# A change to a kernel

A Trainium2 kernel in Tile for eight cores. Each change is traced through the code before it is run; then its result is given, and at the end why.

## The inputs

From the reference program:

~~~python
D_MODEL = 1024
BATCH = 1
SEQ = 512
DEPTH = 2
GRID_W = 64
CTX_LEN = 256
HEAD_DIM = D_MODEL // 16
MLSTM_HEADS = 4
MLSTM_W = MLSTM_HEADS * HEAD_DIM
DIFF_HEADS = 4
DIFF_DV = 2 * HEAD_DIM
DIFF_W = DIFF_HEADS * DIFF_DV
GQA_HEADS = 4
GQA_KV_HEADS = 2
GQA_W = GQA_HEADS * HEAD_DIM
D_MIX = MLSTM_W + DIFF_W + GQA_W
MLSTM_CONV_W = 5
MLSTM_CHUNK = 64
Q_BLOCK = 128
ROPE_THETA = 10000.0
D_FF = (8 * D_MODEL + 3 * 256 - 1) // (3 * 256) * 256
ALPHA = (2 * DEPTH) ** 0.25
BETA = (8 * DEPTH) ** -0.25
LN_EPS = 1e-5
SPLIT_SIZES = (MLSTM_W, MLSTM_W, MLSTM_W, MLSTM_W, 4 * MLSTM_HEADS,
               2 * DIFF_HEADS * HEAD_DIM, 2 * DIFF_HEADS * HEAD_DIM, DIFF_W,
               GQA_W, GQA_KV_HEADS * HEAD_DIM, GQA_KV_HEADS * HEAD_DIM)
IN_COLS = sum(SPLIT_SIZES)
kernel_name = 'hybrid_mlstm_diffattn_gqa_dit_block'
_drawn_inputs = setup_float32
def setup_float32(seed: int = 0) -> dict:
    key = jax.random.key(0)
    ks = jax.random.split(key, 24)
    nrm = lambda k, shape, s: s * jax.random.normal(k, shape, jnp.float32)
    gate_i = nrm(ks[9], (DEPTH, 2 * MLSTM_HEADS), 0.1)
    gate_f = jnp.tile(jnp.linspace(3.0, 6.0, MLSTM_HEADS, dtype=jnp.float32), 2) + nrm(ks[10], (DEPTH, 2 * MLSTM_HEADS), 0.1)
    return {
        'x': nrm(ks[0], (BATCH, SEQ, D_MODEL), 1.0),
        'c': nrm(ks[1], (BATCH, D_MODEL), 1.0),
        'ctx': nrm(ks[2], (BATCH, CTX_LEN, D_MODEL), 1.0),
        'c_ctx': nrm(ks[3], (D_MODEL,), 1.0),
        'w_ada': nrm(ks[4], (DEPTH, D_MODEL, 6 * D_MODEL), 0.5 * D_MODEL ** -0.5),
        'b_ada': nrm(ks[5], (DEPTH, 6 * D_MODEL), 0.01),
        'w_in': nrm(ks[6], (DEPTH, D_MODEL, IN_COLS), D_MODEL ** -0.5),
        'mlstm_conv_w': nrm(ks[7], (DEPTH, MLSTM_CONV_W, 2 * MLSTM_W), MLSTM_CONV_W ** -0.5),
        'mlstm_conv_b': nrm(ks[8], (DEPTH, 2 * MLSTM_W), 0.01),
        'mlstm_gate_b': jnp.concatenate([gate_i, gate_f], axis=-1),
        'mlstm_norm_g': 1.0 + nrm(ks[11], (DEPTH, MLSTM_W), 0.1),
        'diff_lambda': nrm(ks[12], (DEPTH, 4, HEAD_DIM), 0.1),
        'diff_norm_g': 1.0 + nrm(ks[13], (DEPTH, DIFF_DV), 0.1),
        'gqa_q_norm_g': 1.0 + nrm(ks[14], (DEPTH, HEAD_DIM), 0.1),
        'gqa_k_norm_g': 1.0 + nrm(ks[15], (DEPTH, HEAD_DIM), 0.1),
        'w_out': nrm(ks[16], (DEPTH, D_MIX, D_MODEL), BETA * D_MIX ** -0.5),
        'ln1_g': 1.0 + nrm(ks[17], (DEPTH, D_MODEL), 0.1),
        'ln1_b': nrm(ks[18], (DEPTH, D_MODEL), 0.01),
        'w_ffn_in': nrm(ks[19], (DEPTH, D_MODEL, 2 * D_FF), D_MODEL ** -0.5),
        'w_ffn_out': nrm(ks[20], (DEPTH, D_FF, D_MODEL), BETA * D_FF ** -0.5),
        'ln2_g': 1.0 + nrm(ks[21], (DEPTH, D_MODEL), 0.1),
        'ln2_b': nrm(ks[22], (DEPTH, D_MODEL), 0.01),
    }
def setup_float32(seed=0):
    import zlib
    import numpy as np
    out = dict(_drawn_inputs(seed))
    spreads = {}
    factors = {'ctx': 2.847,
     'b_ada': 8.0,
     'mlstm_conv_w': 3.388,
     'mlstm_conv_b': 200.0,
     'mlstm_norm_g': 8.0,
     'diff_lambda': 8.0,
     'diff_norm_g': 6.99,
     'gqa_q_norm_g': 8.0,
     'gqa_k_norm_g': 8.0,
     'ln1_b': 4.065,
     'ln2_b': 3.876}
    for name, (base, spread) in spreads.items():
        noise = np.random.default_rng([zlib.crc32(name.encode()), seed]).standard_normal(out[name].shape)
        drawn = base * np.exp(spread * noise) if base else spread * noise
        out[name] = __import__('jax').numpy.asarray(drawn.astype(out[name].dtype))
    for name, factor in factors.items():
        out[name] = (out[name] * factor).astype(out[name].dtype)
    return out
def setup_inputs():
    return {k: jnp.asarray(v).astype(jnp.bfloat16) for k, v in setup_float32(0).items()}
~~~

## The kernel

This version passes the check below. Parts that the changes do not touch are left out, as marked.

~~~python
import math
import numpy as np
import ml_dtypes
import concourse.bass as bass
from concourse import mybir
AF = mybir.ActivationFunctionType
ALU = mybir.AluOpType
AX = mybir.AxisListType
BF = mybir.dt.bfloat16
F32 = mybir.dt.float32
G8 = [list(range(8))]
D = 1024
KT = 8
DFF = 2816
HID = DFF // 8
EPS = 1e-5
ALPHA = 4 ** 0.25
LN_SET = "natural_log_exp_and_others"
O_MQ, O_MK, O_MV, O_MO, O_MG = 0, 256, 512, 768, 1024
O_DQ, O_DK, O_DV = 1040, 1552, 2064
O_GQ, O_GK, O_GV = 2576, 2832, 2960
C_VM, C_VD, C_VG, C_GT = 0, 65, 194, 259
N_V = 259
N_VG = 275
def input_shard_spec():
    return {}
def _rope():
    t = np.arange(512)
    inv = 10000.0 ** (-np.arange(16, dtype=np.float64) / 16)
    ar = (t // 64)[:, None] * inv
    ac = (t % 64)[:, None] * inv
    ang = np.concatenate([ar, ar, ac, ac], axis=-1)
    return np.cos(ang).T, np.sin(ang).T
# ... lines 34 to 50 left out
    cb = np.concatenate(
        [ident, rot, tri_f, tri_b, np.ones((128, 128)), np.full((128, 128), 1.0 / D), cos2, sin2, ones_v], axis=1
    )
# ... lines 54 to 77 left out
def kernel(tc, ins, outs):
    nc = tc.nc
    cb_np, cp_np, cf_np, oh_np = _tables()
    cb_d, cp_d = nc.inline_tensor(cb_np, name="cb_tab"), nc.inline_tensor(cp_np, name="cp_tab")
# ... lines 82 to 86 left out
    with ExitStack() as es:
# ... lines 88 to 91 left out
        sm = es.enter_context(tc.sbuf_pool(name="sm", bufs=2))
        psA = es.enter_context(tc.psum_pool(name="psA", bufs=2))
        psB = es.enter_context(tc.psum_pool(name="psB", bufs=4))
        def pa(shape=(128, 1024), dt=F32):
            return psA.tile([128, 1024], F32, name="pa", tag="pa")
        def pb(shape=None):
            return psB.tile([128, 512], F32, name="pb", tag="pb")
# ... lines 99 to 101 left out
        ld = nc.sync.dma_start
# ... lines 103 to 105 left out
        def phase(name):
            if cur[0] is not None:
                cur[0].__exit__(None, None, None)
            ins_ = nc.cur_bb.bb.instructions
            prev = [i.name for i in ins_[seen[0]:] if i.engine == mybir.EngineType.Activation]
            pre = nc.scalar.preload_act_table_set(name)
            for p in prev:
                tc.add_manual_dep(pre.ins, p, mybir.DependencyInfo(mybir.DependencyClass.NoSync, mybir.DependencyReason.DATA), reason="act table order")
            seen[0] = len(nc.cur_bb.bb.instructions)
            cur[0] = tc.issue_after(pre.ins)
            cur[0].__enter__()
        def gate(dst, src):
            nc.gpsimd.tensor_copy(out=dst, in_=src)
        prA = cst.tile([28, 128], BF, name="prA")
        ld(out=prA[0:8, :], in_=ins["c"][0].rearrange("(k p) -> k p", p=128))
        ld(out=prA[8:16, :], in_=ins["c_ctx"][:].rearrange("(k p) -> k p", p=128))
        cb = cst.tile([128, cb_np.shape[1]], BF, name="cb")
        ld(out=cb[:, 0:128], in_=cb_d[:, 0:128])
        xtok = sb.tile([96, D], BF, name="xtok", tag="t3c")
        ld(out=xtok[0:64, :], in_=ins["x"][0].rearrange("(j i b) d -> j b i d", j=4, b=2)[bass.ds(sp_h, 1), bass.ds(sp_b, 1)].rearrange("a b i d -> (a b i) d"))
        ld(out=xtok[64:96, :], in_=ins["ctx"][0].rearrange("(j i b) d -> j b i d", j=4, b=2)[bass.ds(sp_h, 1), bass.ds(sp_b, 1)].rearrange("a b i d -> (a b i) d"))
        wada = wp.tile([128, 2, KT, 768], BF, name="wada", tag="wfo")
        def load_ada(l, parts):
            w = ins["w_ada"][l].rearrange("(k p) c -> p k c", p=128)
            for k0 in range(0, KT, KT // parts):
                ld(out=wada[:, l, k0:k0 + KT // parts, :], in_=w[:, k0:k0 + KT // parts, bass.ds(768 * sp, 768)])
# ... lines 132 to 134 left out
        cosK, sinK, onesV = cb[:, 768:1280], cb[:, 1280:1792], cb[:, 1792:1792 + N_V]
        def load_in(l, after=None, mid=None):
            w = ins["w_in"][l].rearrange("(k p) c -> p k c", p=128)
            t = {}
            big = wp.tile([128, KT * 851], BF, name="win", tag="wio")
            pos = [0]
            def carve(n):
                v = big[:, pos[0]:pos[0] + KT * n].rearrange("p (k c) -> p k c", k=KT)
                pos[0] += KT * n
                return v
            t["F1"] = carve(128)
            if l == 1:
                gate(t["F1"][0:1, 0, 0:1], after)
            ld(out=t["F1"][:, :, 0:64], in_=w[:, :, bass.ds(O_MQ + 64 * sp_h, 64)])
            ld(out=t["F1"][:, :, 64:128], in_=w[:, :, bass.ds(O_MK + 64 * sp_h, 64)])
            t["Q2"] = carve(128)
            ld(out=t["Q2"][:, :, 0:64], in_=w[:, :, bass.ds(O_GQ + 64 * sp_h, 64)])
            ld(out=t["Q2"][:, :, 64:128], in_=w[:, :, bass.ds(O_MO + 64 * sp_h, 64)])
            t["V"] = carve(N_VG)
            for c in (C_VM + 64, C_VD + 128, C_VG + 64):
                dve.memset(t["V"][:, :, c:c + 1], 0.0)
            ld(out=t["V"][:, :, C_VM:C_VM + 64], in_=w[:, :, bass.ds(O_MV + 64 * sp_h, 64)])
            ld(out=t["V"][:, :, C_VD:C_VD + 128], in_=w[:, :, bass.ds(O_DV + 128 * sp_h, 128)])
            ld(out=t["V"][:, :, C_VG:C_VG + 64], in_=w[:, :, bass.ds(O_GV + 64 * sp_kv, 64)])
            ld(out=t["V"][:, :, C_GT:C_GT + 16], in_=w[:, :, O_MG:O_MG + 16])
            t["F3"] = carve(64)
            if l == 0:
                gate(t["F3"][0:1, 0, 0:1], after)
            ld(out=t["F3"], in_=w[:, :, bass.ds(O_GK + 64 * sp_kv, 64)])
            t["F2"] = carve(128)
            ld(out=t["F2"], in_=w[:, :, bass.ds(O_DK + 128 * sp_h, 128)])
            t["Q1"] = carve(128)
            ld(out=t["Q1"], in_=w[:, :, bass.ds(O_DQ + 128 * sp_h, 128)])
            if mid is not None:
                mid()
            return t
        prm = cst.tile([128, 128], BF, name="prm")
# ... lines 172 to 174 left out
        ld(out=prm[64:74, :].rearrange("r (a c) -> r a c", a=2),
           in_=ins["mlstm_conv_w"][:].rearrange("l k (a h c) -> (l k) a h c", a=2, h=4)[:, :, bass.ds(sp_h, 1), :].rearrange("r a h c -> r a (h c)"))
        ld(out=prm[74:76, :].rearrange("r (a c) -> r a c", a=2),
           in_=ins["mlstm_conv_b"][:].rearrange("l (a h c) -> l a h c", a=2, h=4)[:, :, bass.ds(sp_h, 1), :].rearrange("r a h c -> r a (h c)"))
        ld(out=prm[76:78, 0:64], in_=ins["mlstm_norm_g"][:, bass.ds(64 * sp_h, 64)])
        ld(out=prm[78:80, 0:64], in_=ins["gqa_q_norm_g"][:])
        ld(out=prm[80:82, 0:64], in_=ins["gqa_k_norm_g"][:])
        gbt = cst.tile([128, 2, 16], BF, name="gbt")
        onehot = cst.tile([128, 4], F32, name="onehot")
        ld(out=gbt[:].rearrange("p a b -> p (a b)"), in_=ins["mlstm_gate_b"][:].rearrange("a b -> (a b)").partition_broadcast(128))
        ld(out=onehot[:], in_=oh_d[bass.ds(sp_h, 1)].rearrange("a p c -> (a p) c"))
        prm2 = cst.tile([64, 128], BF, name="prm2")
        def load_ln():
            for i, n in enumerate(("ln1_g", "ln1_b", "ln2_g", "ln2_b")):
                ld(out=prm2[16 * i:16 * i + 16, :], in_=ins[n][:].rearrange("l (k p) -> (l k) p", p=128))
        gx = xp.tile([128, 6144], BF, name="gx", tag="gbuf")
        def load_out(l, after=None):
            t = wp.tile([128, 4, 2, D], BF, name="wo", tag="wo")
            w = ins["w_out"][l]
            if after is not None:
                gate(t[0:1, 0, 0, 0:1], after)
            for hh in range(4):
                ld(out=t[0:64, hh, 0, :], in_=w[64 * hh:64 * hh + 64, :])
                ld(out=t[64:128, hh, 0, :], in_=w[256 + 128 * hh:256 + 128 * hh + 64, :])
                ld(out=t[0:64, hh, 1, :], in_=w[256 + 128 * hh + 64:256 + 128 * hh + 128, :])
                ld(out=t[64:128, hh, 1, :], in_=w[768 + 64 * hh:768 + 64 * hh + 64, :])
            return t
        def load_ffn_in(l):
            t = wp.tile([128, KT, 2, HID], BF, name="wfi", tag="wio")
            w = ins["w_ffn_in"][l].rearrange("(k p) (g c) -> p k g c", p=128, g=2)
            for g in range(2):
                ld(out=t[:, :, g, :], in_=w[:, :, g, bass.ds(HID * sp, HID)])
            return t
        def load_ffn_out(l, after=None):
            t = wp.tile([128, 8, 3, D], BF, name="wfo", tag="wfo")
            w = ins["w_ffn_out"][l]
            if after is not None:
                gate(t[0:1, 0, 0, 0:1], after)
            for r in range(8):
                ld(out=t[:, r, 0:2, :], in_=w[HID * r:HID * r + 256, :].rearrange("(t p) d -> p t d", p=128))
                ld(out=t[0:96, r, 2, :], in_=w[HID * r + 256:HID * r + 352, :])
            return t
        xres = xp.tile([128, KT, 96], F32, name="xres", bufs=2)
        xoL = xp.tile([128, KT, 64], BF, name="xoL")
        xoC = xp.tile([128, KT, 32], BF, name="xoC")
        csb = cst.tile([128, KT, 2], BF, name="csb")
        bada = cst.tile([128, 12], F32, name="bada")
        cpz = psB.tile([128, 16], BF, name="cpz", tag="pb")
        nc.tensor.transpose(cpz[:], prA[0:16, :], identb[0:16, 0:16])
        act(out=csb[:], in_=cpz[:].rearrange("p (w k) -> p k w", w=2), func=AF.Silu)
        tp = psB.tile([128, KT, 96], BF, name="tpx", tag="pb")
# ... lines 226 to 230 left out
        bpz = psB.tile([128, 28], BF, name="bpz", tag="pb")
        nc.tensor.transpose(bpz[:], prA[:], identb[0:28, 0:28])
        dve.tensor_copy(out=bada[:], in_=bpz[:, 16:28])
        def gather(dst, src):
            with tc.collective(replica_groups=G8, shared_outs=[dst[:]], sems=1) as cc:
                n = cc.remote_dma_broadcast_einops(dst[:], src, remote_sem=cc.sems[0], repeat="R p f -> S p R f")
                cc.wait_inc(cc.sems[0], n, acquire=[dst[:]])
        def a2a(dst, src):
            with tc.collective(replica_groups=G8, shared_outs=[dst[:]], sems=1) as cc:
                n = cc.remote_dma_broadcast_einops(dst[:], src[:], remote_sem=cc.sems[0], rearrange="R p S f -> S p R f")
                cc.wait_inc(cc.sems[0], n, acquire=[dst[:]])
        gxL = gx[:, 0:4096].rearrange("p (r f) -> p r f", r=8)
        gxC = gx[:, 4096:6144].rearrange("p (r f) -> p r f", r=8)
        modm = [cst.tile([128, 6, 2], F32, name=f"modm{l}") for l in range(2)]
        modt = [cst.tile([128, 8, 12], F32, name=f"modt{l}") for l in range(2)]
        def ada(l):
            mp = pb()
            for i in range(6):
                for k in range(KT):
                    mm(mp[:, 2 * i:2 * i + 2], lhsT=wada[:, l, k, 128 * i:128 * i + 128], rhs=csb[:, k, :], start=(k == 0), stop=(k == KT - 1))
            dve.tensor_tensor(out=modm[l][:], in0=mp[:, 0:12].rearrange("p (a b) -> p a b", b=2),
                              in1=bada[:, 6 * l:6 * l + 6].unsqueeze(2).to_broadcast([128, 6, 2]), op=ALU.add)
            gather(modt[l], modm[l][:].rearrange("p a b -> p (a b)"))
        gather(gxL, xoL[:].rearrange("p k t -> p (k t)"))
        ada(0)
        gather(gxC, xoC[:].rearrange("p k t -> p (k t)"))
        def mod(l, m, which):
            return modt[l][:].rearrange("p r (i w) -> p (r i) w", w=2)[:, 8 * m:8 * m + 8, which]
        win = [load_in(0, gx[0:1, 4096:4097], load_ln)]
        ld(out=cb[:, 128:], in_=cb_d[:, 128:])
        cf = cst.tile([128, cf_np.shape[1]], F32, name="cf")
        ld(out=cf[:], in_=cf_d[:])
        identf, selm = cf[:, 0:128], cf[0:97, 128:130]
        negsel = [cf[0:97, 130:258], cf[0:97, 258:386]]
        cp = cst.tile([128, cp_np.shape[2]], BF, name="cp")
        ld(out=cp[:], in_=cp_d[bass.ds(sp_b, 1)].rearrange("a p c -> (a p) c"))
        mask = [[cp[:, 128 * (2 * d + e):128 * (2 * d + e) + 128] for e in range(2)] for d in range(2)]
        cosQ, sinQ = cp[:, 512:768], cp[:, 768:1024]
        lvt = cst.tile([128, 2, 256], BF, name="lvt")
        ld(out=lvt[:].rearrange("p a b -> p (a b)"), in_=ins["diff_lambda"][:].rearrange("l a b -> (l a b)").partition_broadcast(128))
        dgt = cst.tile([128, 2, 128], BF, name="dgt")
        ld(out=dgt[:].rearrange("p a b -> p (a b)"), in_=ins["diff_norm_g"][:].rearrange("l a -> (l a)").partition_broadcast(128))
        par = [dict(gb=gbt[:, l], lv=lvt[:, l], dg=dgt[:, l]) for l in range(2)]
        load_ada(1, 1)
        sc1p = cst.tile([128, 2, KT], F32, name="sc1p")
        for wch in range(2):
            dve.tensor_scalar(out=sc1p[:, wch], in0=mod(0, 1, wch), scalar1=1.0, scalar2=None, op0=ALU.add)
        xm = xp.tile([128, 6144], BF, name="xm")
        xmL = xm[:, 0:4096].rearrange("p (r k t) -> p r k t", r=8, k=KT)
        xmC = xm[:, 4096:6144].rearrange("p (r k t) -> p r k t", r=8, k=KT)
        for k in range(KT):
            dve.tensor_scalar(out=xmL[:, :, k, :], in0=gxL.rearrange("p r (k t) -> p r k t", k=KT)[:, :, k, :],
                              scalar1=sc1p[:, 0, k:k + 1], scalar2=mod(0, 0, 0)[:, k:k + 1], op0=ALU.mult, op1=ALU.add)
            act(out=xmC[:, :, k, :], in_=gxC.rearrange("p r (k t) -> p r k t", k=KT)[:, :, k, :], func=AF.Identity,
                scale=sc1p[:, 1, k:k + 1], bias=mod(0, 0, 1)[:, k:k + 1])
        prt = psB.tile([128, 128], BF, name="prt", tag="pb")
        nc.tensor.transpose(prt[:], prm[:], identb)
        prmT = cst.tile([128, 128], F32, name="prmT")
        dve.tensor_copy(out=prmT[:], in_=prt[:])
        epst = cst.tile([128, 1], F32, name="epst")
        dve.memset(epst[:], EPS)
        def affine(l_mod, m_sc, m_sh, g, b, name):
            gg = cst.tile([128, 2, KT], F32, name=name + "g")
            bb = cst.tile([128, 2, KT], F32, name=name + "b")
            for wch in range(2):
                t1 = sm.tile([128, KT], F32, name="aff")
# ... lines 297 to 300 left out
            gx_ = cst.tile([128, KT, 96], BF, name="affgx", tag="affgx")
            bx_ = cst.tile([128, KT, 96], BF, name="affbx", tag="affbx")
# ... lines 303 to 308 left out
        for l in range(2):
            P = par[l]
            P["cbf"] = prmT[:, 74 + l:75 + l]
            P["kgf"] = prmT[0:64, 80 + l:81 + l]
            P["cwd"] = cst.tile([128, 5, 128], BF, name=f"cwd{l}")
            for i in range(5):
                dve.tensor_scalar(out=P["cwd"][:, i, :], in0=identb, scalar1=prmT[:, 64 + 5 * l + i:65 + 5 * l + i], scalar2=None, op0=ALU.mult)
            P["qg8"] = cst.tile([64, 1], F32, name=f"qg8{l}")
            dve.tensor_scalar(out=P["qg8"][:], in0=prmT[0:64, 78 + l:79 + l], scalar1=0.125, scalar2=None, op0=ALU.mult)
            P["mgh"] = cst.tile([64, 1], F32, name=f"mgh{l}")
            dve.tensor_scalar(out=P["mgh"][:], in0=prmT[0:64, 76 + l:77 + l], scalar1=0.5, scalar2=None, op0=ALU.mult)
        def make_lam():
            for l in range(2):
                P = par[l]
                lam_init = 0.8 - 0.6 * math.exp(-0.3 * l)
                lv = P["lv"].rearrange("p (a b) -> p a b", a=4)
                pr = sm.tile([128, 2, 64], F32, name="lvp", bufs=1)
                dve.tensor_tensor(out=pr[:], in0=lv[:, 0::2, :], in1=lv[:, 1::2, :], op=ALU.mult)
                s2 = sm.tile([128, 2], F32, name="lvs")
                dve.tensor_reduce(out=s2[:], in_=pr[:], axis=AX.X, op=ALU.add)
                e2 = sm.tile([128, 2], F32, name="lve")
                act(out=e2[:], in_=s2[:], func=AF.Exp)
                nl = cst.tile([128, 1], F32, name=f"nlam{l}")
                dve.scalar_tensor_tensor(out=nl[:], in0=e2[:, 1:2], scalar=-lam_init, in1=e2[:, 0:1], op0=ALU.add, op1=ALU.subtract)
                lam.append(nl)
                P["dgs"] = cst.tile([128, 128], F32, name=f"dgs{l}")
                dve.tensor_scalar(out=P["dgs"][:], in0=P["dg"], scalar1=1.0 - lam_init, scalar2=None, op0=ALU.mult)
        uL = sb.tile([128, 516], BF, name="uL")
        uC = sb.tile([128, 260], BF, name="uC")
        a97 = sb.tile([128, 6, 97], F32, name="a97")
        RM = sb.tile([97, 768], F32, name="RM")
        hs = sb.tile([128, 8, 3, 96], BF, name="hs")
        negc = cst.tile([33, 1], F32, name="negc")
        dve.memset(negc[:], -3e38)
        nz = sb.tile([128, 9, 65], BF, name="nz")
        qa = [sb.tile([65, 384], BF, name=f"qa{m}") for m in range(3)]
        ka = [sb.tile([65, 768], BF, name=f"ka{m}") for m in range(3)]
        ys = sb.tile([128, 1536], BF, name="ys")
        for t in (uL, uC, a97, RM, nz, hs, ys):
            nc.gpsimd.memset(t[:], 0.0)
        og = sb.tile([128, 384], F32, name="og")
# ... lines 350 to 352 left out
        def keep_warm(n, ins):
            with tc.issue_after(ins.ins):
                t = pb()
                for _ in range(n):
                    mm(t[:], lhsT=identb, rhs=cosK, start=True, stop=True)
        wfi_box = [None]
        lnbox = []
        def ln_prep():
            prt2 = psB.tile([128, 64], BF, name="prt2", tag="pb")
            nc.tensor.transpose(prt2[:], prm2[:], identb[0:64, 0:64])
            lnT = cst.tile([128, 64], F32, name="lnT")
            dve.tensor_copy(out=lnT[:], in_=prt2[:])
            lnp = lnT[:].rearrange("p (n l k) -> p n l k", n=4, l=2)
            lnpa = cst.tile([128, 4, 2, KT], F32, name="lnpa")
            dve.tensor_scalar(out=lnpa[:], in0=lnp, scalar1=ALPHA, scalar2=None, op0=ALU.mult)
            lnbox.extend([lnp, lnpa])
        def mixer(l, xmL, xmC, W, last):
            P = par[l]
# ... lines 371 to 375 left out
            rco = rc.rearrange("p k (j b) t -> p k j b t", b=2)
            def projK(w, m):
                t = pa()
                for k in range(KT):
                    mm(t[0:m, 0:512], lhsT=w[:, k, 0:m], rhs=rl[:, k], start=(k == 0), stop=(k == KT - 1))
                for k in range(KT):
                    mm(t[0:m, 512:768], lhsT=w[:, k, 0:m], rhs=rc[:, k], start=(k == 0), stop=(k == KT - 1))
                return t
            def projQ(w):
                t = pb()
                for k in range(KT):
                    mm(t[:, 0:256], lhsT=w[:, k, :], rhs=rlo[:, k, :, bass.ds(pe_b, 1), :], start=(k == 0), stop=(k == KT - 1))
                if not last:
                    for k in range(KT):
                        mm(t[:, 256:384], lhsT=w[:, k, :], rhs=rco[:, k, :, bass.ds(pe_b, 1), :], start=(k == 0), stop=(k == KT - 1))
                return t
            def tlat(ap):
                return ap.rearrange("p (j i b) -> p j b i", j=4, b=2)
            def slat(ap):
                return ap.rearrange("p (j b i) -> p j b i", j=4, b=2)
            def own(ap):
                return ap.rearrange("p (x b) -> p b x", b=2)[:, bass.ds(pe_b, 1), :]
            f1 = projK(W["F1"], 128)
            act(out=tlat(uL[:, 2:514]), in_=slat(f1[:, 0:512]), func=AF.Copy)
            dve.tensor_copy(out=tlat(uC[:, 2:258]), in_=slat(f1[:, 512:768]))
            q2 = projQ(W["Q2"])
            act(out=og[0:64, 0:nq], in_=q2[64:128, 0:nq], func=AF.Tanh, scale=0.5)
            dve.tensor_scalar(out=og[0:64, 0:nq], in0=og[0:64, 0:nq], scalar1=P["mgh"][:], scalar2=P["mgh"][:], op0=ALU.mult, op1=ALU.add)
            cv = pa()
            for i in range(5):
# ... lines 406 to 408 left out
            qT = sb.tile([64, 768], BF, name="qT")
            kT = sb.tile([64, 768], BF, name="kT")
            act(out=qT[:], in_=cv[0:64, 0:768], func=AF.Silu, bias=P["cbf"][0:64])
            act(out=kT[:], in_=cv[64:128, 0:768], func=AF.Silu, bias=P["cbf"][64:128])
            phase(LN_SET)
            if l == 0:
                make_lam()
            xv = xp.tile([128, 6144], BF, name="xv", tag="gbuf")[:].rearrange("p (s k t) -> p s k t", s=6, k=KT)
            for si in range(6):
                dst = xv[:, si].rearrange("p k (ji b) -> p b k ji", b=2)
                for bb in range(2):
                    if si < 4:
                        (nc.gpsimd if si % 2 else dve).tensor_copy(out=dst[:, bb], in_=xmL[:, 2 * si + bb])
                    else:
                        c = si - 4
                        for jj in range(2):
                            act(out=dst[:, bb, :, 32 * jj:32 * jj + 32], in_=xmC[:, 4 * c + 2 * jj + bb], func=AF.Copy)
            vv = sb.tile([128, 6, N_V], BF, name="vv", tag="t3c")
            gall = sm.tile([128, 6, 16], F32, name="gall")
            for pr in range(3):
                t = pa()
                for u in range(2):
                    si = 2 * pr + u
                    for k in range(KT):
                        lw = xv[:, si, k, :]
                        mm(t[:, 512 * u:512 * u + N_VG], lhsT=lw, rhs=W["V"][:, k, :], start=(k == 0), stop=(k == KT - 1))
                tv = t[:].rearrange("p (u c) -> p u c", u=2)
                dve.tensor_tensor(out=gall[:, 2 * pr:2 * pr + 2, :], in0=tv[:, :, C_GT:C_GT + 16],
                                  in1=P["gb"].unsqueeze(1).to_broadcast([128, 2, 16]), op=ALU.add)
                dve.tensor_tensor(out=vv[:, 2 * pr:2 * pr + 2, :], in0=tv[:, :, 0:N_V],
                                  in1=onesV.unsqueeze(1).to_broadcast([128, 2, N_V]), op=ALU.add)
            gs = sm.tile([128, 24, 4], F32, name="gs", bufs=1)
            dve.tensor_tensor(out=gs[:], in0=gall[:].rearrange("p s (a h) -> p (s a) h", h=4),
                              in1=onehot[:].unsqueeze(1).to_broadcast([128, 24, 4]), op=ALU.mult)
            g4 = sm.tile([128, 6, 4], F32, name="g4")
            dve.tensor_reduce(out=g4[:].rearrange("p s a -> p (s a)"), in_=gs[:], axis=AX.X, op=ALU.add)
            fv = g4[:, :, 2:4]
            ab = sm.tile([128, 6, 2], F32, name="ab")
            dve.scalar_tensor_tensor(out=ab[:], in0=fv, scalar=-1.0, in1=fv, op0=ALU.mult, op1=ALU.max)
            act(out=ab[:], in_=ab[:], func=AF.Exp, scale=-1.0)
            act(out=ab[:], in_=ab[:], func=AF.Ln, bias=1.0)
            lf = sm.tile([128, 6, 2], F32, name="lf")
            dve.scalar_tensor_tensor(out=lf[:], in0=fv, scalar=0.0, in1=ab[:], op0=ALU.min, op1=ALU.subtract)
            lf3 = sm.tile([128, 2, 6, 3], BF, name="lf3")
            r1 = sm.tile([128, 6, 2], F32, name="lfr")
# ... lines 454 to 462 left out
            for d in range(2):
                mm(bp[:, 18 * d:18 * d + 18], lhsT=(triF, triB)[d], rhs=lf3[:, d].rearrange("p s c -> p (s c)"), start=True, stop=False)
                for n, (src, lo, hi) in enumerate(pref[d]):
                    mm(bpv[:, d, lo:hi, :], lhsT=onesb, rhs=lf3[:, d, src:src + 1, :].to_broadcast([128, hi - lo, 3]),
                       start=False, stop=(n == len(pref[d]) - 1))
            av = a97[:, :, 0:33:32]
            bv = a97[:, :, 64:97:32]
            dve.tensor_reduce(out=bv.rearrange("p s d -> p d s"), in_=bpv, axis=AX.X, op=ALU.add)
            dve.tensor_tensor(out=av, in0=g4[:, :, 0:2], in1=bv, op=ALU.subtract)
            if l == 0:
                ada(1)
                ln_prep()
            def rope(dsts, src, n, cos, sin, m):
                rp_ = pb()
                mm(rp_[0:m, 0:n], lhsT=rotT[0:m, 0:m], rhs=src, start=True, stop=True)
                t1 = sm.tile([128, 512], BF, name="rt1", bufs=1)
                t2 = sm.tile([128, 512], BF, name="rt2", bufs=1)
                (nc.gpsimd if n == 512 else dve).tensor_tensor(out=t1[0:m, 0:n], in0=src, in1=cos[0:m, 0:n], op=ALU.mult)
                dve.tensor_tensor(out=t2[0:m, 0:n], in0=rp_[0:m, 0:n], in1=sin[0:m, 0:n], op=ALU.mult)
                for i, dst in enumerate(dsts):
                    dve.tensor_tensor(out=dst, in0=t1[64 * i:64 * i + 64, 0:n], in1=t2[64 * i:64 * i + 64, 0:n], op=ALU.add)
            def rstd_of(x, n, wide):
                sq = sm.tile([64, 768], BF, name="sq", tag="sqe", bufs=1)
                act(out=sq[:, 0:n], in_=x, func=AF.Square)
                rs = sm.tile([64, 768], F32, name="rs", bufs=1)
                for lo in range(0, n, 512):
                    hi = min(n, lo + 512)
                    ss = pb()
                    mm(ss[0:64, 0:hi - lo], lhsT=onesb[0:64, 0:64], rhs=sq[:, lo:hi], start=True, stop=True)
                    act(out=rs[:, lo:hi], in_=ss[0:64, 0:hi - lo], func=AF.Ln, scale=1.0 / 64, bias=epst[0:64, :])
                act(out=rs[:, 0:n], in_=rs[:, 0:n], func=AF.Exp, scale=-0.5)
                return rs
            qg, kg = qa[2], ka[2]
            rs = rstd_of(q2[0:64, 0:nq], nq, False)
            qn = sm.tile([64, 256], BF, name="qn", bufs=1)
            dve.scalar_tensor_tensor(out=qn[:], in0=q2[0:64, 0:256], scalar=P["qg8"][:], in1=rs[:, 0:256], op0=ALU.mult, op1=ALU.mult)
            if not last:
                dve.scalar_tensor_tensor(out=qg[0:64, 256:384], in0=q2[0:64, 256:384], scalar=P["qg8"][:], in1=rs[:, 256:384], op0=ALU.mult, op1=ALU.mult)
            rope([qg[0:64, 0:256]], qn[:], 256, cosQ, sinQ, 64)
            f3 = projK(W["F3"], 64)
            rp = pa()
            for si in range(6):
                nc.tensor.transpose(rp[0:97, 128 * si:128 * si + 128], a97[:, si, :], identf)
            ar = rp
            act(out=RM[64:97, :], in_=rp[64:97, 0:768], func=AF.Copy)
            sc = dve.tensor_tensor_scan
            sc(out=RM[0:1, 512:768], data0=ar[0:1, 512:768], data1=negc[0:1, 0:1].to_broadcast([1, 256]), initial=0.0, op0=ALU.max, op1=ALU.max)
            sc(out=RM[0:1, 0:512], data0=ar[0:1, 0:512], data1=negc[0:1, 0:1].to_broadcast([1, 512]), initial=RM[0:1, 767:768], op0=ALU.max, op1=ALU.max)
            sc(out=RM[32:33, 767:511:-1], data0=ar[32:33, 767:511:-1], data1=negc[32:33, 0:1].to_broadcast([1, 256]), initial=0.0, op0=ALU.max, op1=ALU.max)
            sc(out=RM[32:33, 511::-1], data0=ar[32:33, 511::-1], data1=negc[32:33, 0:1].to_broadcast([1, 512]), initial=RM[32:33, 512:513], op0=ALU.max, op1=ALU.max)
            rs = rstd_of(f3[0:64, 0:768], 768, True)
            kn = sm.tile([64, 512], BF, name="kn", bufs=1)
            f3s = sm.tile([64, 768], BF, name="f3s", bufs=1)
            dve.scalar_tensor_tensor(out=f3s[:], in0=f3[0:64, 0:768], scalar=P["kgf"], in1=rs[:], op0=ALU.mult, op1=ALU.mult)
            act(out=tlat(kn[:]), in_=slat(f3s[:, 0:512]), func=AF.Copy)
            act(out=tlat(kg[0:64, 512:768]), in_=slat(f3s[:, 512:768]), func=AF.Copy)
            rope([kg[0:64, 0:512]], kn[:], 512, cosK, sinK, 64)
            q1 = projQ(W["Q1"])
            qr = sm.tile([128, 256], BF, name="qr", bufs=1)
            act(out=qr[:], in_=q1[:, 0:256], func=AF.Copy, scale=0.125)
            if not last:
                for i in range(2):
                    act(out=qa[i][0:64, 256:384], in_=q1[64 * i:64 * i + 64, 256:384], func=AF.Copy, scale=0.125)
            rope([qa[0][0:64, 0:256], qa[1][0:64, 0:256]], qr[:], 256, cosQ, sinQ, 128)
            f2 = projK(W["F2"], 128)
            kr = sm.tile([128, 512], BF, name="kr", bufs=1)
            act(out=tlat(kr[:]), in_=slat(f2[:, 0:512]), func=AF.Copy)
            for i in range(2):
                act(out=tlat(ka[i][0:64, 512:768]), in_=slat(f2[64 * i:64 * i + 64, 512:768]), func=AF.Copy)
            rope([ka[0][0:64, 0:512], ka[1][0:64, 0:512]], kr[:], 512, cosK, sinK, 128)
            rop = pb()
            mm(rop[0:97, 0:256], lhsT=identf[0:97, 0:97], rhs=own(RM[:, 0:512]), start=True, stop=True)
            if not last:
                mm(rop[0:97, 256:384], lhsT=identf[0:97, 0:97], rhs=own(RM[:, 512:768]), start=True, stop=True)
            RMo = sb.tile([97, 384], F32, name="RMo")
            act(out=RMo[:, 0:nq], in_=rop[0:97, 0:nq], func=AF.Copy)
            mcp = pb()
            for t in range(nt3):
                mm(mcp[:, 2 * t:2 * t + 2], lhsT=RMo[:, 128 * t:128 * t + 128], rhs=selm, start=True, stop=True)
            expm = sm.tile([128, 3, 2], F32, name="expm")
            act(out=expm[:, 0:nt3, :].rearrange("p t d -> p (t d)"), in_=mcp[:, 0:2 * nt3], func=AF.Exp, scale=-1.0)
# ... lines 544 to 548 left out
            Mb = xp.tile([128, 3072], F32, name="Mb", tag="gbuf")
# ... lines 550 to 575 left out
            def lstm_step(s):
                if s >= 4:
                    e = s - 4
                    S = pb()
# ... lines 580 to 582 left out
                    wt = sm.tile([128, 2, 384], BF, name="wt")
                    sw = sm.tile([128, 2, 384], BF, name="sw")
# ... lines 585 to 591 left out
                else:
                    j, tau, e = s, s // 2, s % 2
                    lo, n = [128 * tau, 0], [256 - 128 * tau, 128 * tau + 128]
                    S = pb()
                    mm(S[:, 0:256], lhsT=kT[:, 128 * s:128 * s + 128], rhs=own(qT[:, 0:512]), start=True, stop=True)
                    wt = sm.tile([128, 2, 384], BF, name="wt")
                    sw = sm.tile([128, 2, 384], BF, name="sw")
# ... lines 599 to 614 left out
            ytok = sb.tile([128, 3, 256], BF, name="ytok", tag="t3b")
            nvd = nv.rearrange("p (d t) c -> p d t c", d=2)[:, :, 0:nt3, :]
            def lstm_tail():
                rc_ = sm.tile([128, 2, 3], F32, name="rcp")
# ... lines 619 to 623 left out
                hh = sm.tile([128, 2, 3, 64], F32, name="hh", bufs=1)
# ... lines 625 to 627 left out
                st6 = sm.tile([128, 3, 6], F32, name="st6")
                mv = sm.tile([128, 3, 2], F32, name="mv")
# ... lines 630 to 632 left out
                rsd = sm.tile([128, 3], F32, name="rsd")
# ... lines 634 to 637 left out
            pts = [sm.tile([128, 6, 256], BF, name="pt", tag="pt", bufs=3) for m in range(3)]
            ptc = sm.tile([128, 3, 2, 128], BF, name="ptc", bufs=1)
            def smax(m):
                q, k = qa[m], ka[m]
                for t in range(2):
                    S = pa()
                    mm(S[:, 0:512], lhsT=q[0:64, 128 * t:128 * t + 128], rhs=k[0:64, 0:512], start=True, stop=True)
                    mm(S[:, 512:768], lhsT=q[0:64, 128 * t:128 * t + 128], rhs=k[0:64, 512:768], start=True, stop=True)
                    dve.tensor_reduce(out=nz[:, 3 * m + t, 64:65], in_=S[:, 0:768], axis=AX.X, op=ALU.max, negate=True)
            def smax_ctx():
                S = pa()
                for m in range(3):
                    mm(S[:, 256 * m:256 * m + 256], lhsT=qa[m][0:64, 256:384], rhs=ka[m][0:64, 512:768], start=True, stop=True)
                dve.tensor_reduce(out=nz[:, 2:9:3, 64], in_=S[:, 0:768].rearrange("p (m c) -> p m c", m=3), axis=AX.X, op=ALU.max, negate=True)
            def rows(m):
                nr = pb()
                for t in range(2):
                    mm(nr[0:65, 128 * t:128 * t + 128], lhsT=nz[:, 3 * m + t, :], rhs=identb, start=True, stop=True)
                act(out=qa[m][64:65, 0:256], in_=nr[64:65, 0:256], func=AF.Copy)
            def score(m):
                for s0, ns in ((0, 4), (4, 2)):
                    T = pa()
                    for s in range(ns):
                        mm(T[:, 256 * s:256 * s + 256], lhsT=ka[m][:, 128 * (s0 + s):128 * (s0 + s) + 128], rhs=qa[m][:, 0:256], start=True, stop=True)
                    act(out=pts[m][:, s0:s0 + ns, :].rearrange("p a b -> p (a b)"), in_=T[:, 0:256 * ns], func=AF.Exp)
            def score_ctx():
                nr = pb()
                for m in range(3):
                    mm(nr[0:65, 128 * m:128 * m + 128], lhsT=nz[:, 3 * m + 2, :], rhs=identb, start=True, stop=True)
                for m in range(3):
                    act(out=qa[m][64:65, 256:384], in_=nr[64:65, 128 * m:128 * m + 128], func=AF.Copy)
                T = pa()
                for m in range(3):
                    for s in range(2):
                        mm(T[:, 256 * m + 128 * s:256 * m + 128 * s + 128], lhsT=ka[m][:, 512 + 128 * s:640 + 128 * s], rhs=qa[m][:, 256:384], start=True, stop=True)
                act(out=ptc[:].rearrange("p m a b -> p (m a b)"), in_=T[:, 0:768], func=AF.Exp)
            def pv(m):
# ... lines 675 to 682 left out
                r = sm.tile([128, 3], F32, name="r3")
# ... lines 684 to 708 left out
            oo = sm.tile([128, 3, 128], F32, name="oo", bufs=1)
            o2 = sm.tile([128, 3, 128], F32, name="o2", tag="sqe", bufs=1)
# ... lines 711 to 716 left out
            ssq = sm.tile([128, 3], F32, name="ssq")
# ... lines 718 to 724 left out
            ty = psB.tile([128, 2, 384], BF, name="ty", tag="pb")
# ... lines 726 to 740 left out
        def proj_ln(steps, xr, l, m_gate, nw, warm):
            r = sb.tile([128, KT, 96], F32, name="lnr", tag="t3a")
            st = sb.tile([128, KT, 2, 96], BF, name="lnst", tag="t3b")
# ... lines 744 to 746 left out
            def stats(p):
                for k in (2 * p, 2 * p + 1):
                    last_mm[0] = mm(spv, lhsT=meanb, rhs=st[:, k, :, 0:nw], start=(k == 0), stop=(k == KT - 1))
# ... lines 750 to 768 left out
            msq = sm.tile([128, 96], F32, name="msq")
            rs = sm.tile([128, 96], F32, name="lnrs")
            mub = sm.tile([128, 96], BF, name="mub")
            rsb = sm.tile([128, 96], BF, name="rsb")
# ... lines 773 to 780 left out
        def apply_aff(dstL, dstC, ln, gg, bb, nw):
            r, st, spv, rs, mub, rsb = ln
            e = sm.tile([128, KT, 96], BF, name="lne", tag="sqe", bufs=1)
# ... lines 784 to 796 left out
        def residual(ln, g, b, nw):
            r, st, spv, rs, mub, rsb = ln
            rv = r[:, :, 0:nw]
            dve.tensor_tensor(out=rv, in0=rv, in1=spv[:, 0:1, :].to_broadcast([128, KT, nw]), op=ALU.subtract)
            dve.tensor_tensor(out=rv, in0=rv, in1=rs[:, 0:nw].unsqueeze(1).to_broadcast([128, KT, nw]), op=ALU.mult)
            xn = xp.tile([128, KT, 96], F32, name="xres", bufs=2)
            for k in range(KT):
                act(out=xn[:, k, 0:nw], in_=r[:, k, 0:nw], func=AF.Identity, scale=g[:, k:k + 1], bias=b[:, k:k + 1])
            return xn
        def ffn_in(gL, gC, wfi, nw):
            rl = gL.rearrange("p r k t -> p k r t")
            rc = gC.rearrange("p r k t -> p k r t")
            for grp, lo, hi in ((rl, 0, 64), (rc, 64, 96))[:2 if nw == 96 else 1]:
                n = 8 * (hi - lo)
                for ht in range(3):
# ... lines 812 to 817 left out
                    sg = sm.tile([128, 512], BF, name="sg")
# ... lines 819 to 823 left out
        def out_steps(wo, nw):
            rY = recvY[:, :, 0:2 * nw].rearrange("p (h b) (a t) -> p h b a t", b=2, a=2)
            return [((lambda m, hh=hh, a=a: wo[:, hh, a, 128 * m:128 * m + 128]),
                     rY[:, hh, bass.ds(pe_b, 1), a, :].rearrange("p b t -> p (b t)")) for hh in range(4) for a in range(2)]
        def ffn_steps(wfo, nw):
            rH = recvH[:].rearrange("p r (h t) -> p r h t", h=3)
            out = []
            for rr in range(8):
                for ht in range(3):
                    kk = 128 if ht < 2 else 96
                    out.append(((lambda m, rr=rr, ht=ht, kk=kk: wfo[0:kk, rr, ht, 128 * m:128 * m + 128]), rH[0:kk, rr, ht, 0:nw]))
            return out
        uoL, uoC = xoL, xoC
        def g2(t):
            return t.rearrange("p r k t -> p r (k t)") if isinstance(t, bass.AP) else t[:].rearrange("p r k t -> p r (k t)")
        def gather_x(full, parts):
            with tc.collective(replica_groups=G8, shared_outs=[full], sems=len(parts)) as cc:
                inc = [cc.remote_dma_broadcast_einops(d, src, remote_sem=cc.sems[i], repeat="R p f -> S p R f") for i, (d, src) in enumerate(parts)]
                for i, (d, src) in enumerate(parts):
                    cc.wait_inc(cc.sems[i], inc[i], acquire=[d])
        def xparts(lat, ctx, uL_, uC_, nw):
            out = [(lat[:, :, 4 * q:4 * q + 4, :].rearrange("p r k t -> p r (k t)"), uL_[:, 4 * q:4 * q + 4, :].rearrange("p k t -> p (k t)")) for q in range(2)]
            if nw == 96:
                out.append((ctx.rearrange("p r k t -> p r (k t)"), uC_[:].rearrange("p k t -> p (k t)")))
            return out
        wo = wfo = None
        for l in range(2):
# ... lines 851 to 857 left out
            recvY = xp.tile([128, 8, 2 * 96], BF, name="recvY", tag="recv")
# ... lines 859 to 864 left out
            gt = xp.tile([128, 6144], BF, name="gt", tag="gbuf")
# ... lines 866 to 874 left out
            recvH = xp.tile([128, 8, 3 * 96], BF, name="recvH", tag="recv")
# ... lines 876 to 889 left out
            else:
                gx_ = cst.tile([128, KT, 96], BF, name="affgx", tag="affgx")
                bx_ = cst.tile([128, KT, 96], BF, name="affbx", tag="affbx")
# ... lines 893 to 896 left out
        otok = sb.tile([64, D], BF, name="otok", tag="t3c")
        for hf in range(2):
            to = psB.tile([64, 512], BF, name="to", tag="pb")
# ... lines 900 to 905 left out
        oall = wp.tile([64, 8, D], BF, name="oall", tag="wo")
# ... lines 907 to 914 left out
~~~

## The check

Each version is built for the chip and then run in the instruction-level simulator with its race detector on. The run must end, and the outputs must be finite and agree with the reference within bounds. A version can fail by a data race, a semaphore race, a deadlock, NaN or inf, wrong values, a read of memory that it has not written, or a refusal by the build. The simulator fills memory that was never written with NaN and refuses most reads of bytes that still belong to an earlier tile. Tile gives a tile its slot at its first write; tiles of one tag take their slots in the order in which the code first writes them, while other ready work may be reordered; a deadlock over slots is found when the kernel is built.

## Change 1, to the kernel above

~~~diff
--- before.py
+++ after.py
@@ -159,6 +159,7 @@
             ld(out=t["V"][:, :, C_GT:C_GT + 16], in_=w[:, :, O_MG:O_MG + 16])
             t["F3"] = carve(64)
             if l == 0:
+                ld(out=cb[:, 128:], in_=cb_d[:, 128:])
                 gate(t["F3"][0:1, 0, 0:1], after)
             ld(out=t["F3"], in_=w[:, :, bass.ds(O_GK + 64 * sp_kv, 64)])
             t["F2"] = carve(128)
@@ -257,7 +258,6 @@
         def mod(l, m, which):
             return modt[l][:].rearrange("p r (i w) -> p (r i) w", w=2)[:, 8 * m:8 * m + 8, which]
         win = [load_in(0, gx[0:1, 4096:4097], load_ln)]
-        ld(out=cb[:, 128:], in_=cb_d[:, 128:])
         cf = cst.tile([128, cf_np.shape[1]], F32, name="cf")
         ld(out=cf[:], in_=cf_d[:])
         identf, selm = cf[:, 0:128], cf[0:97, 128:130]
@@ -278,11 +278,17 @@
         xm = xp.tile([128, 6144], BF, name="xm")
         xmL = xm[:, 0:4096].rearrange("p (r k t) -> p r k t", r=8, k=KT)
         xmC = xm[:, 4096:6144].rearrange("p (r k t) -> p r k t", r=8, k=KT)
+        gxLv = gxL.rearrange("p r (k t) -> p r k t", k=KT)
+        gxCv = gxC.rearrange("p r (k t) -> p r k t", k=KT)
+        def modv(dst, src, k, w):
+            dve.tensor_scalar(out=dst[:, :, k, :], in0=src[:, :, k, :], scalar1=sc1p[:, w, k:k + 1], scalar2=mod(0, 0, w)[:, k:k + 1], op0=ALU.mult, op1=ALU.add)
         for k in range(KT):
-            dve.tensor_scalar(out=xmL[:, :, k, :], in0=gxL.rearrange("p r (k t) -> p r k t", k=KT)[:, :, k, :],
-                              scalar1=sc1p[:, 0, k:k + 1], scalar2=mod(0, 0, 0)[:, k:k + 1], op0=ALU.mult, op1=ALU.add)
-            act(out=xmC[:, :, k, :], in_=gxC.rearrange("p r (k t) -> p r k t", k=KT)[:, :, k, :], func=AF.Identity,
-                scale=sc1p[:, 1, k:k + 1], bias=mod(0, 0, 1)[:, k:k + 1])
+            modv(xmL, gxLv, k, 0)
+        for k in range(KT):
+            if k < 3:
+                act(out=xmC[:, :, k, :], in_=gxCv[:, :, k, :], func=AF.Identity, scale=sc1p[:, 1, k:k + 1], bias=mod(0, 0, 1)[:, k:k + 1])
+            else:
+                modv(xmC, gxCv, k, 1)
         prt = psB.tile([128, 128], BF, name="prt", tag="pb")
         nc.tensor.transpose(prt[:], prm[:], identb)
         prmT = cst.tile([128, 128], F32, name="prmT")
@@ -401,6 +407,8 @@
             q2 = projQ(W["Q2"])
             act(out=og[0:64, 0:nq], in_=q2[64:128, 0:nq], func=AF.Tanh, scale=0.5)
             dve.tensor_scalar(out=og[0:64, 0:nq], in0=og[0:64, 0:nq], scalar1=P["mgh"][:], scalar2=P["mgh"][:], op0=ALU.mult, op1=ALU.add)
+            q2s = sm.tile([64, 384], BF, name="q2s", bufs=1)
+            act(out=q2s[:, 0:nq], in_=q2[0:64, 0:nq], func=AF.Copy)
             cv = pa()
             for i in range(5):
                 mm(cv[:, 0:512], lhsT=P["cwd"][:, i, :], rhs=uL[:, i:i + 512], start=(i == 0), stop=(i == 4))
@@ -422,7 +430,7 @@
                     else:
                         c = si - 4
                         for jj in range(2):
-                            act(out=dst[:, bb, :, 32 * jj:32 * jj + 32], in_=xmC[:, 4 * c + 2 * jj + bb], func=AF.Copy)
+                            (dve if c else nc.gpsimd).tensor_copy(out=dst[:, bb, :, 32 * jj:32 * jj + 32], in_=xmC[:, 4 * c + 2 * jj + bb])
             vv = sb.tile([128, 6, N_V], BF, name="vv", tag="t3c")
             gall = sm.tile([128, 6, 16], F32, name="gall")
             for pr in range(3):
@@ -437,6 +445,7 @@
                                   in1=P["gb"].unsqueeze(1).to_broadcast([128, 2, 16]), op=ALU.add)
                 dve.tensor_tensor(out=vv[:, 2 * pr:2 * pr + 2, :], in0=tv[:, :, 0:N_V],
                                   in1=onesV.unsqueeze(1).to_broadcast([128, 2, N_V]), op=ALU.add)
+            f3 = projK(W["F3"], 64)
             gs = sm.tile([128, 24, 4], F32, name="gs", bufs=1)
             dve.tensor_tensor(out=gs[:], in0=gall[:].rearrange("p s (a h) -> p (s a) h", h=4),
                               in1=onehot[:].unsqueeze(1).to_broadcast([128, 24, 4]), op=ALU.mult)
@@ -469,6 +478,24 @@
             bv = a97[:, :, 64:97:32]
             dve.tensor_reduce(out=bv.rearrange("p s d -> p d s"), in_=bpv, axis=AX.X, op=ALU.add)
             dve.tensor_tensor(out=av, in0=g4[:, :, 0:2], in1=bv, op=ALU.subtract)
+            f3s = sm.tile([64, 768], BF, name="f3s", bufs=1)
+            act(out=tlat(f3s[:, 0:512]), in_=slat(f3[0:64, 0:512]), func=AF.Copy)
+            act(out=tlat(f3s[:, 512:768]), in_=slat(f3[0:64, 512:768]), func=AF.Copy)
+            q1 = projQ(W["Q1"])
+            qr = sm.tile([128, 256], BF, name="qr", bufs=1)
+            act(out=qr[:], in_=q1[:, 0:256], func=AF.Copy, scale=0.125)
+            if not last:
+                for i in range(2):
+                    act(out=qa[i][0:64, 256:384], in_=q1[64 * i:64 * i + 64, 256:384], func=AF.Copy, scale=0.125)
+            rp = pa()
+            for si in range(6):
+                nc.tensor.transpose(rp[0:97, 128 * si:128 * si + 128], a97[:, si, :], identf)
+            f2 = projK(W["F2"], 128)
+            act(out=RM[:], in_=rp[0:97, 0:768], func=AF.Copy)
+            kr = sm.tile([128, 512], BF, name="kr", bufs=1)
+            act(out=tlat(kr[:]), in_=slat(f2[:, 0:512]), func=AF.Copy)
+            for i in range(2):
+                act(out=tlat(ka[i][0:64, 512:768]), in_=slat(f2[64 * i:64 * i + 64, 512:768]), func=AF.Copy)
             if l == 0:
                 ada(1)
                 ln_prep()
@@ -493,43 +520,24 @@
                 act(out=rs[:, 0:n], in_=rs[:, 0:n], func=AF.Exp, scale=-0.5)
                 return rs
             qg, kg = qa[2], ka[2]
-            rs = rstd_of(q2[0:64, 0:nq], nq, False)
+            rs = rstd_of(q2s[:, 0:nq], nq, False)
             qn = sm.tile([64, 256], BF, name="qn", bufs=1)
-            dve.scalar_tensor_tensor(out=qn[:], in0=q2[0:64, 0:256], scalar=P["qg8"][:], in1=rs[:, 0:256], op0=ALU.mult, op1=ALU.mult)
+            dve.scalar_tensor_tensor(out=qn[:], in0=q2s[:, 0:256], scalar=P["qg8"][:], in1=rs[:, 0:256], op0=ALU.mult, op1=ALU.mult)
             if not last:
-                dve.scalar_tensor_tensor(out=qg[0:64, 256:384], in0=q2[0:64, 256:384], scalar=P["qg8"][:], in1=rs[:, 256:384], op0=ALU.mult, op1=ALU.mult)
+                dve.scalar_tensor_tensor(out=qg[0:64, 256:384], in0=q2s[:, 256:384], scalar=P["qg8"][:], in1=rs[:, 256:384], op0=ALU.mult, op1=ALU.mult)
             rope([qg[0:64, 0:256]], qn[:], 256, cosQ, sinQ, 64)
-            f3 = projK(W["F3"], 64)
-            rp = pa()
-            for si in range(6):
-                nc.tensor.transpose(rp[0:97, 128 * si:128 * si + 128], a97[:, si, :], identf)
-            ar = rp
-            act(out=RM[64:97, :], in_=rp[64:97, 0:768], func=AF.Copy)
+            rope([qa[0][0:64, 0:256], qa[1][0:64, 0:256]], qr[:], 256, cosQ, sinQ, 128)
+            rs = rstd_of(f3s[:], 768, True)
+            kn = sm.tile([64, 512], BF, name="kn", bufs=1)
+            dve.scalar_tensor_tensor(out=kn[:], in0=f3s[:, 0:512], scalar=P["kgf"], in1=rs[:, 0:512], op0=ALU.mult, op1=ALU.mult)
+            dve.scalar_tensor_tensor(out=kg[0:64, 512:768], in0=f3s[:, 512:768], scalar=P["kgf"], in1=rs[:, 512:768], op0=ALU.mult, op1=ALU.mult)
+            rope([kg[0:64, 0:512]], kn[:], 512, cosK, sinK, 64)
+            rope([ka[0][0:64, 0:512], ka[1][0:64, 0:512]], kr[:], 512, cosK, sinK, 128)
             sc = dve.tensor_tensor_scan
-            sc(out=RM[0:1, 512:768], data0=ar[0:1, 512:768], data1=negc[0:1, 0:1].to_broadcast([1, 256]), initial=0.0, op0=ALU.max, op1=ALU.max)
-            sc(out=RM[0:1, 0:512], data0=ar[0:1, 0:512], data1=negc[0:1, 0:1].to_broadcast([1, 512]), initial=RM[0:1, 767:768], op0=ALU.max, op1=ALU.max)
-            sc(out=RM[32:33, 767:511:-1], data0=ar[32:33, 767:511:-1], data1=negc[32:33, 0:1].to_broadcast([1, 256]), initial=0.0, op0=ALU.max, op1=ALU.max)
-            sc(out=RM[32:33, 511::-1], data0=ar[32:33, 511::-1], data1=negc[32:33, 0:1].to_broadcast([1, 512]), initial=RM[32:33, 512:513], op0=ALU.max, op1=ALU.max)
-            rs = rstd_of(f3[0:64, 0:768], 768, True)
-            kn = sm.tile([64, 512], BF, name="kn", bufs=1)
-            f3s = sm.tile([64, 768], BF, name="f3s", bufs=1)
-            dve.scalar_tensor_tensor(out=f3s[:], in0=f3[0:64, 0:768], scalar=P["kgf"], in1=rs[:], op0=ALU.mult, op1=ALU.mult)
-            act(out=tlat(kn[:]), in_=slat(f3s[:, 0:512]), func=AF.Copy)
-            act(out=tlat(kg[0:64, 512:768]), in_=slat(f3s[:, 512:768]), func=AF.Copy)
-            rope([kg[0:64, 0:512]], kn[:], 512, cosK, sinK, 64)
-            q1 = projQ(W["Q1"])
-            qr = sm.tile([128, 256], BF, name="qr", bufs=1)
-            act(out=qr[:], in_=q1[:, 0:256], func=AF.Copy, scale=0.125)
-            if not last:
-                for i in range(2):
-                    act(out=qa[i][0:64, 256:384], in_=q1[64 * i:64 * i + 64, 256:384], func=AF.Copy, scale=0.125)
-            rope([qa[0][0:64, 0:256], qa[1][0:64, 0:256]], qr[:], 256, cosQ, sinQ, 128)
-            f2 = projK(W["F2"], 128)
-            kr = sm.tile([128, 512], BF, name="kr", bufs=1)
-            act(out=tlat(kr[:]), in_=slat(f2[:, 0:512]), func=AF.Copy)
-            for i in range(2):
-                act(out=tlat(ka[i][0:64, 512:768]), in_=slat(f2[64 * i:64 * i + 64, 512:768]), func=AF.Copy)
-            rope([ka[0][0:64, 0:512], ka[1][0:64, 0:512]], kr[:], 512, cosK, sinK, 128)
+            sc(out=RM[0:1, 512:768], data0=RM[0:1, 512:768], data1=negc[0:1, 0:1].to_broadcast([1, 256]), initial=0.0, op0=ALU.max, op1=ALU.max)
+            sc(out=RM[0:1, 0:512], data0=RM[0:1, 0:512], data1=negc[0:1, 0:1].to_broadcast([1, 512]), initial=RM[0:1, 767:768], op0=ALU.max, op1=ALU.max)
+            sc(out=RM[32:33, 767:511:-1], data0=RM[32:33, 767:511:-1], data1=negc[32:33, 0:1].to_broadcast([1, 256]), initial=0.0, op0=ALU.max, op1=ALU.max)
+            sc(out=RM[32:33, 511::-1], data0=RM[32:33, 511::-1], data1=negc[32:33, 0:1].to_broadcast([1, 512]), initial=RM[32:33, 512:513], op0=ALU.max, op1=ALU.max)
             rop = pb()
             mm(rop[0:97, 0:256], lhsT=identf[0:97, 0:97], rhs=own(RM[:, 0:512]), start=True, stop=True)
             if not last:
~~~

### Trace

1. Hunks in order.
 - `load_in`: the load of `cb[:, 128:]` now sits before the F3 gate for l == 0. The old load after the call is removed.
 - Modulation: `modv` on DVE writes `xmL`, and `xmC` for k = 3..7. ACT keeps k = 0..2.
 - New `q2s` [64,384] BF in `sm`, a copy of `q2[0:64]` (tag pb).
 - `xv` slices 4 and 5: the copies go from ACT to gpsimd and dve.
 - `f3 = projK(...)` moves to just after the `pr` loop (tag pa).
 - `f3s`, `q1`, `qr`, `rp`, `f2`, `RM` and `kr` move before `ada(1)`. `RM[:]` is now copied whole.
 - The q and k norms read `q2s` and `f3s`, and the ropes are reordered.
 - The scans read `RM` in place of `ar` in PSUM.

2. The constant load. `cb` and `cb_d` exist before `win = [load_in(0, ...)]`, and the branch `if l == 0` runs once. The destination bytes are the same and the load is issued earlier, so every reader still follows it in trace order. Does it stall the sync queue? It has no gate of its own. It precedes `gate(t["F3"]...)`, which waits for the context gather, so it waits for less than before. `cosK`, `sinK` and `onesV` are only views of it.

3. `modv`. For w = 0, k = 0: `dst[:, :, 0, :]` is [128,8,64] and the source is the same shape. The scalars are `sc1p[:, 0, 0:1]` and `mod(0, 0, 0)[:, 0:1]`, both F32 [128,1]. For w = 1, k = 7: shape [128,8,32], scalars `sc1p[:, 1, 7:8]` and `mod(0,0,1)[:, 7:8]`, the same operands ACT had. Identity(scale·x + bias) equals mult then add. k = 0..2 on ACT and 3..7 on DVE cover all eight slices, so nothing of `xmC` stays unwritten.

4. `xv`. si = 4 gives c = 0, so gpsimd copies `xmC[:, 0+2jj+bb]`. si = 5 gives c = 1, so dve copies `xmC[:, 4+2jj+bb]`. All operands are SBUF, which gpsimd may reach. Could two engines write interleaved bf16 elements of one slice? The elements for bb = 0 and 1 alternate, but both come from the same engine for a given si. Each copy stays on its own partitions, so no Q7 core reads another core's output.

5. The act table. `q2s` is a Copy before `phase(LN_SET)`, and the phase ties the preload behind earlier Activation instructions. The Trainium skill's ScalarE page says copy is a filler function in every set. The moved ACT copies come after the phase under `issue_after`. No function lands in the wrong set.

6. pa slots (2). First writes in order: f1, cv, t0, t1, t2, f3, rp, f2.
 - With f1 in slot 0: cv 1, t0 0, t1 1, t2 0, f3 1, rp 0, f2 1.
 - f3 needs t1 free, which the `gall` and `vv` adds of pr = 1 give.
 - rp needs t2 free, the adds of pr = 2.
 - f2 needs f3 free: its readers are the two `f3s` copies, written before f2 in the code. They wait on the f3 matmuls, and on no later pa tile.
 - rp is freed by `act(out=RM[:], ...)`, which needs the six transposes.
 Is there a cycle? The transposes wait for `a97`, which depends on `bp` and the gate chain, none of which needs a pa slot in the printed lines. No wait points back, provided the omitted lines 454 to 462 follow that pattern.

7. pb slots (4). q2 is now released by the Tanh and the `q2s` copy, earlier than before, when it lived until the norm. Then come bp, q1, the ada(1) tile, prt2 and the rope and rstd tiles. q1 is read by `qr` and, when not last, the two qa copies directly after it. No tile waits on its own successor.

8. sm tags with bufs=1. `rs` from the q call is last read by the qn and qg multiplies, written before the k call. `sq` (tag sqe) ends with its matmul. `rt1` and `rt2` are used rope by rope, in code order. `kr` and `qr` are written earlier and read later, with no second writer in the layer. `f3s` moved but keeps its size, so SBUF growth is q2s alone, 768 B. The total cannot be formed from the printed lines.

9. Layout of `f3s`. Formerly `f3s` was in projection order and the copies to `kn` and `kg` applied tlat. Now `tlat(f3s[:, 0:512])` and `tlat(f3s[:, 512:768])` permute at the evacuation. Is `rs` in the same order? `rstd_of(f3s[:], 768, True)` squares the permuted tile, so rs column t belongs to f3s column t. `kn` takes columns 0:512 and `kg[0:64, 512:768]` the rest, both token order as before. The gain `kgf` is still applied once. For l = 1, `q2s[:, 0:nq]` writes 256 columns and only those are read.

10. Rounding. q2 and f3 now pass once through bf16 before the norm. kn was rounded to bf16 already. The gains are scaled by 8, so logits are sensitive, yet the added error is of the size already made by rounding qn, kn and the roped operands. It stays a small risk rather than a fault.

11. `RM[:]` whole. Formerly rows other than 0, 32 and 64..96 kept the memset zero. Now rows 0..96 come from the transposes of `a97`, whose unused columns were memset to 0.0 and whose written columns are 0, 32, 64, 96. So the unused rows are zero again and the matmul with identf meets no NaN. The ACT read starts at partition 0, 97 partitions, over two banks that lie in one tile, as `cv[0:64, 0:768]` is read. In layer 1, the copy overwrites rows 0 and 32 with fresh data before the scans.

12. The scans in place. First: out and data0 both `RM[0:1, 512:768]`, element for element. A scan has two SBUF tensor inputs, RM at partition 0 and negc at 0, then 32 and 32. Do they differ in quadrant? They do not, so neither the hang nor the back end's refusal on different start partitions applies; `initial` at `RM[0:1, 767:768]` and `RM[32:33, 512:513]` lies in those same partitions. Second scan: out 0:512, initial at 767, written by the first. The reversed pair writes 767 down to 512, then reads 512. Is a later element overwritten before it is read? Each position is read and written by the same step, and the two-input scan reads one element at a time, so no half-split stream occurs. DVE read-after-write between scans is covered by Tile's tracked dependency.

13. Other new operands. The `scalar_tensor_tensor` inputs `q2s`, `f3s`, `rs` and the scalars all start at partition 0. The removed name `ar` has no printed reader left; omitted lines 544 to 575 cannot be checked.

14. Weighing: no printed line shows an unordered access, an unwritten read or a slot cycle. The riskiest new access is the in-place scan on RM after the full copy, closed by identical out and data0 patterns and by `act(out=RM[:], in_=rp[0:97, 0:768])` before it. Extra bf16 rounding comes next. The forecast is a pass.

Verdict before the run: it passes the check (chance of passing: 87 in 100).

### Result

The version was refused by the build.

~~~text
ValueError: Not enough space for pool "sm" with 38.625 kb per partition, max_allocated=0 in MemoryType.SB. There was 38.15625 kb per partition left
Pool allocated at kernel.py:105
~~~

## Trying a fix

The build says that pool `sm` needs 38.625 kb per partition and 38.15625 kb was left: 0.46875 kb, or 480 bytes, too much. The only new `sm` tile is `q2s`, [64, 384] in bf16 with bufs=1, so 768 bytes. `f3s`, `qr` and `kr` only move. Without `q2s` the pool needs 37.875 kb, which fits with 288 bytes to spare. Step 8 names the 768 bytes but leaves the total open. The repair has to give back at least 480 bytes. `kn` takes 1024 bytes and is first written after the last readers of `q2s`, the `Square` and the `qn` and `qg` multiplies; its ropes end before layer 1 writes `q2s`. Sharing that slot recovers all 768. A tag shared with `lvp` would be worse: `make_lam` writes `lvp` while `q2s` is live.

~~~diff
--- before.py
+++ after.py
@@ -408,5 +408,5 @@
             act(out=og[0:64, 0:nq], in_=q2[64:128, 0:nq], func=AF.Tanh, scale=0.5)
             dve.tensor_scalar(out=og[0:64, 0:nq], in0=og[0:64, 0:nq], scalar1=P["mgh"][:], scalar2=P["mgh"][:], op0=ALU.mult, op1=ALU.add)
-            q2s = sm.tile([64, 384], BF, name="q2s", bufs=1)
+            q2s = sm.tile([64, 384], BF, name="q2s", tag="qkn", bufs=1)
             act(out=q2s[:, 0:nq], in_=q2[0:64, 0:nq], func=AF.Copy)
             cv = pa()
@@ -529,5 +529,5 @@
             rope([qa[0][0:64, 0:256], qa[1][0:64, 0:256]], qr[:], 256, cosQ, sinQ, 128)
             rs = rstd_of(f3s[:], 768, True)
-            kn = sm.tile([64, 512], BF, name="kn", bufs=1)
+            kn = sm.tile([64, 512], BF, name="kn", tag="qkn", bufs=1)
             dve.scalar_tensor_tensor(out=kn[:], in0=f3s[:, 0:512], scalar=P["kgf"], in1=rs[:, 0:512], op0=ALU.mult, op1=ALU.mult)
             dve.scalar_tensor_tensor(out=kg[0:64, 512:768], in0=f3s[:, 512:768], scalar=P["kgf"], in1=rs[:, 512:768], op0=ALU.mult, op1=ALU.mult)
~~~

One slot of 1024 bytes serves both tiles, so `sm` returns to 37.875 kb, 288 bytes under the room left. First writes alternate `q2s`, `kn`, `q2s`, `kn`, and each waits only for readers that the code writes earlier, so no slot cycle arises. What remains is a fault that the refusal hid: the in-place scans, the moved PSUM tiles or the added bf16 rounding. None shows in the printed lines, so a pass is likely. Chance of passing: 88 in 100.

The patched version passed the check.

The run confirms the cause: the build accepts the space and the simulator finds no other fault; the patched version was not run on a chip. The patch cures the fault for the check, and every line of the change stays. It gives up only freedom of order: `kn` waits for the readers of `q2s`, and layer 1's `q2s` for those of layer 0's `kn`.

## Why change 1 failed

The rule that decides is the build's own: a pool must fit into what the other pools leave of a partition, and each tag takes its slots times its largest tile. A tile on 64 partitions still reserves its bytes on all 128. Before the change these lines read `q2[0:64]` straight from PSUM, so they took no SBUF for it and the pool fitted by a small margin.

On a chip. The build refuses this version, so no program exists and nothing reaches a chip.

The trace in hindsight. Step 8 went wrong. It found the right figure, "SBUF growth is q2s alone, 768 B", then dropped it with "The total cannot be formed from the printed lines", and step 14 forecast a pass. An exact total over all pools does need lines left out, but a close one does not.

The printed tiles of "sm", each slot rounded up to 32 bytes, come to 39552 bytes with `q2s`, which is the size in the message. The printed tiles of the other pools, taken at one slot except `xres` at two and without `affine`'s `gg` and `bb`, come to about 173376 bytes. The Trainium skill's SBUF page gives about 208 KiB usable, so about 39500 would remain for "sm": no real margin. A single call of `affine` adds `gg` and `bb`, 128 bytes, and overruns what remains.

The one-slot figure for those pools is an inference, but it already showed a total within 1 KiB of the limit. Step 14 then ranked the in-place scan as the riskiest access and left space out. Step 6 is also false where it says that nothing in the gate chain needs a `pa` slot: `gall` is read from the three tiles `t = pa()`. No cycle follows, since those tiles come before `rp` in the code.

To carry over. When a change adds a tile under a new tag to a pool in a nearly full SBUF, add up the printed tiles by tag, slots and rounding against the usable size, even if the new tile is under 1 KiB; sharing the tag of a tile at least as large adds no bytes, and is open where the uses of the two tiles do not overlap in the code.
